# Rebalancing the output-gate projections of the second block: fewer fast-product groups, PSUM evacuation by copy for the plain groups, and a later start for the last modulation pass

A Trainium2 kernel in Tile, reviewed for correctness before it was run.

## The reference

~~~python
import jax, jax.numpy as jnp
from jax import lax
import numpy as np
D_MODEL = 2048
BATCH = 1
SEQ = 512
DEPTH = 1
PLE_DIM = 256
D_CONV = D_MODEL // 2
CONV_K = 3
D_REC = D_MODEL // 2
HG_HEAD_DIM = 128
HG_HEADS = D_REC // HG_HEAD_DIM
HG_VDIM = D_REC // HG_HEADS
CHUNK = 64
EPS = 1e-6
LB_FLOOR = 1e-30
IN_SPLITS = [D_CONV, D_CONV, D_CONV, D_CONV,
             D_REC, D_REC, D_REC, D_REC,
             D_MODEL, D_MODEL]
IN_COLS = sum(IN_SPLITS)
def rmsnorm(x, g):
    xf = x.astype(jnp.float32)
    y = xf * lax.rsqrt(jnp.mean(xf * xf, axis=-1, keepdims=True) + EPS)
    return (y * g.astype(jnp.float32)).astype(x.dtype)
def causal_dwconv3(u, w):
    up = jnp.pad(u, ((0, 0), (CONV_K - 1, 0), (0, 0)))
    s = u.shape[1]
    return up[:, 0:s] * w[0] + up[:, 1:s + 1] * w[1] + up[:, 2:s + 2] * w[2]
def hgrn2_chunked(q, k, v, log_f):
    bn, sn, h, kd = q.shape
    vd = v.shape[-1]
    n = sn // CHUNK
    def to_chunks(t):
        return t.reshape(bn, n, CHUNK, h, t.shape[-1]).transpose(1, 0, 3, 2, 4)
    qc, kc, vc, fc = to_chunks(q), to_chunks(k), to_chunks(v), to_chunks(log_f)
    causal = jnp.tril(jnp.ones((CHUNK, CHUNK), dtype=bool))[:, :, None]
    causal_f = causal.astype(jnp.float32)
    def step(state, inp):
        qn, kn, vn, fn = inp
        b = jnp.cumsum(fn, axis=2)
        inter = jnp.einsum('bhtk,bhkv->bhtv', qn * jnp.exp(b), state)
        diff = b[:, :, :, None, :] - b[:, :, None, :, :]
        decay = jnp.exp(jnp.where(causal, diff, 0.0)) * causal_f
        a = jnp.einsum('bhtk,bhtsk,bhsk->bhts', qn, decay, kn)
        o = inter + jnp.einsum('bhts,bhsv->bhtv', a, vn)
        b_last = b[:, :, -1:, :]
        state = (jnp.exp(b_last[:, :, 0, :])[..., None] * state
                 + jnp.einsum('bhsk,bhsv->bhkv', kn * jnp.exp(b_last - b), vn))
        return state, o
    s0 = jnp.zeros((bn, h, kd, vd), jnp.float32)
    _, o = lax.scan(step, s0, (qc, kc, vc, fc))
    return o.transpose(1, 0, 3, 2, 4).reshape(bn, sn, h, vd)
def first_inputs(seed: int = 0) -> dict:
    key = jax.random.key(seed)
    ks = jax.random.split(key, 16)
    f32 = jnp.float32
    nrm = lambda k, shp: jax.random.normal(k, shp, f32)
    return {
        "x": nrm(ks[0], (BATCH, SEQ, D_MODEL)),
        "p": nrm(ks[1], (DEPTH, BATCH, SEQ, PLE_DIM)),
        "norm_mix_g": 1.0 + 0.02 * nrm(ks[2], (DEPTH, D_MODEL)),
        "w_in": nrm(ks[3], (DEPTH, D_MODEL, IN_COLS)) * D_MODEL ** -0.5,
        "conv_w": nrm(ks[4], (DEPTH, CONV_K, D_CONV)) * CONV_K ** -0.5,
        "lb_param": 0.1 * nrm(ks[5], (DEPTH, D_REC)),
        "hg_norm_g": 1.0 + 0.02 * nrm(ks[6], (DEPTH, D_REC)),
        "w_a_out": nrm(ks[7], (DEPTH, D_CONV, D_MODEL)) * D_CONV ** -0.5,
        "w_b_out": nrm(ks[8], (DEPTH, D_REC, D_MODEL)) * D_REC ** -0.5,
        "w_o": nrm(ks[9], (DEPTH, D_MODEL, D_MODEL)) * D_MODEL ** -0.5,
        "ple_norm_g": 1.0 + 0.02 * nrm(ks[10], (DEPTH, D_MODEL)),
        "w_ple_gate": nrm(ks[11], (DEPTH, D_MODEL, D_MODEL)) * D_MODEL ** -0.5,
        "w_ple_proj": nrm(ks[12], (DEPTH, PLE_DIM, D_MODEL)) * PLE_DIM ** -0.5,
        "final_norm_g": 1.0 + 0.02 * nrm(ks[13], (D_MODEL,)),
    }
def first_block(x, p, norm_mix_g, w_in, conv_w, lb_param, hg_norm_g, w_a_out, w_b_out,
              w_o, ple_norm_g, w_ple_gate, w_ple_proj, final_norm_g):
    dt = x.dtype
    bn, sn, _ = x.shape
    lb_sm = jax.nn.softmax(lb_param.astype(jnp.float32), axis=0)
    lb_all = jnp.cumsum(lb_sm, axis=0) - lb_sm[0]
    split_idx = [int(s) for s in np.cumsum(IN_SPLITS)[:-1]]
    for i in range(DEPTH):
        h = rmsnorm(x, norm_mix_g[i])
        u = h @ w_in[i]
        c_g, b_g, xa, za, q, fl, iv, og, ga, gb = jnp.split(u, split_idx, axis=-1)
        ya = b_g * causal_dwconv3(c_g * xa, conv_w[i]) * jax.nn.silu(za)
        lb = jnp.clip(lb_all[i], 0.0, 1.0 - 1e-6)
        flf = fl.astype(jnp.float32)
        log_f = jnp.logaddexp(jnp.log(jnp.maximum(lb, LB_FLOOR)),
                              jnp.log1p(-lb) + jax.nn.log_sigmoid(flf))
        kk = (1.0 - lb) * jax.nn.sigmoid(-flf)
        hshape = (bn, sn, HG_HEADS, HG_HEAD_DIM)
        o = hgrn2_chunked(jax.nn.silu(q.astype(jnp.float32)).reshape(hshape),
                          kk.reshape(hshape),
                          iv.astype(jnp.float32).reshape(bn, sn, HG_HEADS, HG_VDIM),
                          log_f.reshape(hshape))
        o = o * lax.rsqrt(jnp.mean(o * o, axis=-1, keepdims=True) + EPS)
        o = o.reshape(bn, sn, D_REC) * hg_norm_g[i].astype(jnp.float32)
        yb = o.astype(dt) * jax.nn.silu(og)
        m = jax.nn.sigmoid(ga) * (ya @ w_a_out[i]) + jax.nn.sigmoid(gb) * (yb @ w_b_out[i])
        x = x + m @ w_o[i]
        gate = jax.nn.sigmoid(rmsnorm(x, ple_norm_g[i]) @ w_ple_gate[i])
        x = x + gate * (p[i] @ w_ple_proj[i])
    return rmsnorm(x, final_norm_g)
ATTN_WIDTH = D_MODEL // 2
HEAD_DIM_ATTN = 128
N_HEADS_ATTN = ATTN_WIDTH // HEAD_DIM_ATTN
DILATION_PATTERNS = ((128, 1), (512, 4), (2048, 16))
RET_WIDTH = D_MODEL // 2
N_HEADS_RET = 4
RET_V_DIM = RET_WIDTH // N_HEADS_RET
RET_QK_DIM = RET_V_DIM // 2
RET_CHUNK = 128
MIX_WIDTH = ATTN_WIDTH + RET_WIDTH
IN_SPLIT_SIZES = (ATTN_WIDTH, ATTN_WIDTH, ATTN_WIDTH, ATTN_WIDTH,
                  N_HEADS_RET * RET_QK_DIM, N_HEADS_RET * RET_QK_DIM, RET_WIDTH, RET_WIDTH)
IN_PROJ_WIDTH = sum(IN_SPLIT_SIZES)
IN_SPLIT_IDX = tuple(int(i) for i in np.cumsum(IN_SPLIT_SIZES)[:-1])
NORM_EPS = 1e-6
MASK_VALUE = -1e30
def rms_norm(x, g):
    xf = x.astype(jnp.float32)
    y = xf * lax.rsqrt(jnp.mean(xf * xf, axis=-1, keepdims=True) + NORM_EPS)
    return (y * g.astype(jnp.float32)).astype(x.dtype)
def alibi_slopes(n_heads):
    return jnp.exp2(-8.0 * (jnp.arange(n_heads, dtype=jnp.float32) + 1.0) / n_heads)
def dilated_window_attention(q, k, v, window, dilation, slopes):
    b, s, h, e = q.shape
    radius = window // (2 * dilation)
    blk = radius
    sub_len = s // dilation
    n_blk = -(-sub_len // blk)
    pad_len = n_blk * blk
    def to_sub(t):
        return t.reshape(b, sub_len, dilation, h, e)
    qs = jnp.pad(to_sub(q), ((0, 0), (0, pad_len - sub_len), (0, 0), (0, 0), (0, 0)))
    qb = qs.reshape(b, n_blk, blk, dilation, h, e)
    def key_windows(t):
        tp = jnp.pad(to_sub(t), ((0, 0), (blk, blk + pad_len - sub_len), (0, 0), (0, 0), (0, 0)))
        tb = tp.reshape(b, n_blk + 2, blk, dilation, h, e)
        return jnp.concatenate([tb[:, :-2], tb[:, 1:-1], tb[:, 2:]], axis=2)
    kw = key_windows(k)
    vw = key_windows(v)
    scores = jnp.einsum('bnirhe,bnjrhe->bnrhij', qb, kw).astype(jnp.float32)
    i_idx = jnp.arange(blk)[:, None]
    j_idx = jnp.arange(3 * blk)[None, :]
    rel = j_idx - blk - i_idx
    key_pos = jnp.arange(n_blk)[:, None] * blk + jnp.arange(3 * blk)[None, :] - blk
    valid = (key_pos >= 0) & (key_pos < sub_len)
    mask = (jnp.abs(rel) <= radius)[None] & valid[:, None, :]
    dist = (jnp.abs(rel) * dilation).astype(jnp.float32)
    bias = -slopes[:, None, None] * dist[None]
    scores = jnp.where(mask[None, :, None, None], scores + bias[None, None, None], MASK_VALUE)
    m = jnp.max(scores, axis=-1, keepdims=True)
    p = jnp.exp(scores - m)
    den = jnp.sum(p, axis=-1)
    o = jnp.einsum('bnrhij,bnjrhe->bnirhe', p, vw.astype(jnp.float32))
    o = o / den.transpose(0, 1, 4, 2, 3)[..., None]
    lse = (m[..., 0] + jnp.log(den)).transpose(0, 1, 4, 2, 3)
    o = o.reshape(b, pad_len, dilation, h, e)[:, :sub_len].reshape(b, s, h, e)
    lse = lse.reshape(b, pad_len, dilation, h)[:, :sub_len].reshape(b, s, h)
    return o, lse
def dilated_attention_mixture(q, k, v):
    slopes = alibi_slopes(q.shape[2])
    outs, lses = [], []
    for window, dilation in DILATION_PATTERNS:
        o, lse = dilated_window_attention(q, k, v, window, dilation, slopes)
        outs.append(o)
        lses.append(lse)
    w = jax.nn.softmax(jnp.stack(lses, axis=0), axis=0)
    o = jnp.sum(w[..., None] * jnp.stack(outs, axis=0), axis=0)
    return o.astype(v.dtype)
def retention_one_direction(q, k, v, log_gamma):
    b, s, h, dk = q.shape
    dv = v.shape[-1]
    c = RET_CHUNK
    n = s // c
    def chunk(t):
        return t.reshape(b, n, c, h, t.shape[-1]).transpose(1, 0, 3, 2, 4)
    qc, kc, vc = chunk(q), chunk(k), chunk(v)
    idx = jnp.arange(c, dtype=jnp.float32)
    rel = idx[:, None] - idx[None, :]
    lg = log_gamma[:, None, None]
    decay = jnp.where(rel[None] >= 0, jnp.exp(jnp.maximum(rel, 0.0)[None] * lg), 0.0).astype(q.dtype)
    xi = jnp.exp((idx[None] + 1.0) * log_gamma[:, None]).astype(q.dtype)[..., None]
    zeta = jnp.exp((c - 1.0 - idx[None]) * log_gamma[:, None]).astype(q.dtype)[..., None]
    g_chunk = jnp.exp(c * log_gamma).astype(q.dtype)[:, None, None]
    def step(state, inp):
        qi, ki, vi = inp
        inner = jnp.einsum('bhid,bhjd->bhij', qi, ki) * decay
        o = jnp.einsum('bhij,bhje->bhie', inner, vi) + jnp.einsum('bhid,bhde->bhie', qi, state) * xi
        state = state * g_chunk + jnp.einsum('bhjd,bhje->bhde', ki * zeta, vi)
        return state, o
    state0 = jnp.zeros((b, h, dk, dv), dtype=q.dtype)
    _, oc = lax.scan(step, state0, (qc, kc, vc))
    return oc.transpose(1, 0, 3, 2, 4).reshape(b, s, h, dv)
def bidirectional_retention(q, k, v, decay_logit_f, decay_logit_b):
    lg_f = jax.nn.log_sigmoid(decay_logit_f.astype(jnp.float32))
    lg_b = jax.nn.log_sigmoid(decay_logit_b.astype(jnp.float32))
    o_f = retention_one_direction(q, k, v, lg_f)
    o_b = jnp.flip(retention_one_direction(jnp.flip(q, 1), jnp.flip(k, 1), jnp.flip(v, 1), lg_b), 1)
    o = (o_f + o_b).astype(jnp.float32)
    o = o * lax.rsqrt(jnp.mean(o * o, axis=-1, keepdims=True) + NORM_EPS)
    return o.astype(v.dtype)
def hybrid_layer(x, c_act, g, w_ada, b_ada, w_in, w_out, dec_f, dec_b):
    b, s, _ = x.shape
    mod = c_act @ w_ada + b_ada
    shift, scale, gate = jnp.split(mod, 3, axis=-1)
    h = rms_norm(x, g) * (1.0 + scale[:, None]) + shift[:, None]
    proj = jnp.einsum('bsd,df->bsf', h, w_in)
    q_a, k_a, v_a, z_a, q_r, k_r, v_r, z_r = jnp.split(proj, IN_SPLIT_IDX, axis=-1)
    q_a = q_a.reshape(b, s, N_HEADS_ATTN, HEAD_DIM_ATTN) * (HEAD_DIM_ATTN ** -0.5)
    k_a = k_a.reshape(b, s, N_HEADS_ATTN, HEAD_DIM_ATTN)
    v_a = v_a.reshape(b, s, N_HEADS_ATTN, HEAD_DIM_ATTN)
    y_a = dilated_attention_mixture(q_a, k_a, v_a).reshape(b, s, ATTN_WIDTH)
    q_r = q_r.reshape(b, s, N_HEADS_RET, RET_QK_DIM)
    k_r = k_r.reshape(b, s, N_HEADS_RET, RET_QK_DIM) * (RET_QK_DIM ** -0.5)
    v_r = v_r.reshape(b, s, N_HEADS_RET, RET_V_DIM)
    y_r = bidirectional_retention(q_r, k_r, v_r, dec_f, dec_b).reshape(b, s, RET_WIDTH)
    y = jnp.concatenate([y_a * jax.nn.silu(z_a), y_r * jax.nn.silu(z_r)], axis=-1)
    out = jnp.einsum('bsf,fd->bsd', y, w_out)
    return x + gate[:, None] * out
def second_inputs(seed: int = 0) -> dict:
    key = jax.random.key(seed)
    ks = jax.random.split(key, 10)
    f32 = jnp.float32
    x = jax.random.normal(ks[0], (BATCH, SEQ, D_MODEL), f32)
    c = jax.random.normal(ks[1], (BATCH, D_MODEL), f32)
    norm_gain = 1.0 + 0.02 * jax.random.normal(ks[2], (DEPTH, D_MODEL), f32)
    w_ada = 0.5 * D_MODEL ** -0.5 * jax.random.normal(ks[3], (DEPTH, D_MODEL, 3 * D_MODEL), f32)
    b_ada = 0.02 * jax.random.normal(ks[4], (DEPTH, 3 * D_MODEL), f32)
    w_in = D_MODEL ** -0.5 * jax.random.normal(ks[5], (DEPTH, D_MODEL, IN_PROJ_WIDTH), f32)
    w_out = MIX_WIDTH ** -0.5 * jax.random.normal(ks[6], (DEPTH, MIX_WIDTH, D_MODEL), f32)
    gamma = 1.0 - jnp.exp2(-5.0 - jnp.arange(N_HEADS_RET, dtype=f32))
    base_logit = jnp.log(gamma) - jnp.log1p(-gamma)
    ret_decay_logit_f = base_logit[None] + 0.1 * jax.random.normal(ks[7], (DEPTH, N_HEADS_RET), f32)
    ret_decay_logit_b = base_logit[None] + 0.1 * jax.random.normal(ks[8], (DEPTH, N_HEADS_RET), f32)
    final_gain = 1.0 + 0.02 * jax.random.normal(ks[9], (D_MODEL,), f32)
    return {"x": x, "c": c, "norm_gain": norm_gain, "w_ada": w_ada, "b_ada": b_ada,
            "w_in": w_in, "w_out": w_out, "ret_decay_logit_f": ret_decay_logit_f,
            "ret_decay_logit_b": ret_decay_logit_b, "final_gain": final_gain}
def second_block(x, c, norm_gain, w_ada, b_ada, w_in, w_out, ret_decay_logit_f, ret_decay_logit_b, final_gain):
    c_act = jax.nn.silu(c)
    h = x
    for layer in range(DEPTH):
        h = hybrid_layer(h, c_act, norm_gain[layer], w_ada[layer], b_ada[layer], w_in[layer],
                         w_out[layer], ret_decay_logit_f[layer], ret_decay_logit_b[layer])
    return rms_norm(h, final_gain)
def setup_inputs(seed=0):
    out = dict(first_inputs(seed))
    for name, value in second_inputs(seed + 1).items():
        if name != "x":
            out[name + "_2"] = value
    return out
def reference(
    x, p, norm_mix_g, w_in, conv_w, lb_param, hg_norm_g, w_a_out, w_b_out, w_o, ple_norm_g,
    w_ple_gate, w_ple_proj, final_norm_g, c_2, norm_gain_2, w_ada_2, b_ada_2, w_in_2, w_out_2,
    ret_decay_logit_f_2, ret_decay_logit_b_2, final_gain_2,
):
    x = first_block(
        x, p, norm_mix_g, w_in, conv_w, lb_param, hg_norm_g, w_a_out, w_b_out, w_o, ple_norm_g,
        w_ple_gate, w_ple_proj, final_norm_g,
    )
    return second_block(
        x, c_2, norm_gain_2, w_ada_2, b_ada_2, w_in_2, w_out_2, ret_decay_logit_f_2,
        ret_decay_logit_b_2, final_gain_2,
    )
_drawn_inputs = setup_inputs
def setup_inputs(seed=0):
    import zlib
    import numpy as np
    out = dict(_drawn_inputs(seed))
    spreads = {}
    factors = {'norm_mix_g': 3.964,
     'hg_norm_g': 8.0,
     'ple_norm_g': 8.0,
     'final_norm_g': 2.703,
     'norm_gain_2': 8.0,
     'b_ada_2': 3.572,
     'final_gain_2': 2.844}
    for name, (base, spread) in spreads.items():
        noise = np.random.default_rng([zlib.crc32(name.encode()), seed]).standard_normal(out[name].shape)
        drawn = base * np.exp(spread * noise) if base else spread * noise
        out[name] = __import__('jax').numpy.asarray(drawn.astype(out[name].dtype))
    for name, factor in factors.items():
        out[name] = (out[name] * factor).astype(out[name].dtype)
    return out
~~~

## The kernel before

This version passed the check below.

Parts that the change does not touch are left out, as marked.

~~~python
from collections import deque
from contextlib import ExitStack
import numpy as np
import concourse.bass as bass
import concourse.masks as masks
import concourse.tile as tile
from concourse import mybir
F32 = mybir.dt.float32
F32R = mybir.dt.float32r
AF = mybir.ActivationFunctionType
ALU = mybir.AluOpType
P = 128
T = 512
D = 2048
NK = D // P
EPS = 1e-6
LB_FLOOR = 1e-30
HDIM = 128
QSCALE = HDIM ** -0.5
CHUNK = 64
TABW = 896
LEVELS = (4, 8, 16, 32, 64)
N_SLOT = 40
N_RAW = 4
LOOK_DMA = 4
LOOK_SPLIT = 2
N_FAST = 11
N_CONV = 0
FORMS_AT = 12
N_FAST2 = 4
FORMS2_AT = 0
N_WARM = 14
_VEC_COLS = {}
def _vec_layout():
    off = 0
    for name, n in (("g_mix", 16), ("cw0", 8), ("cw1", 8), ("cw2", 8), ("lb", 8), ("g_hg", 8), ("g_ple", 16),
                    ("g_f1", 16), ("g_2", 16), ("b_ada", 48), ("g_f2", 16), ("decf", 4), ("decb", 4)):
        _VEC_COLS[name] = (off, off + n)
        off += n
    return off
N_VEC = _vec_layout()
class Slab:
    def __init__(self, pool):
        self.pool = pool
        self.slots = deque(range(N_SLOT))
        self.halves = deque()
        self.where = {}
        self.count = 0
        self.relax = None
    def has(self, w=0, n=0):
        return len(self.slots) >= w + max(0, n - len(self.halves) + 1) // 2
    def _slot(self, dt):
        s = self.slots.popleft()
        self.count += 1
        return s, self.pool.tile([P, 2, T], dt, name=f"s{self.count}", tag=f"s{s}", bufs=1)
    def w(self, dt=F32):
        for _ in range(4000):
            if self.slots:
                break
            self.relax()
        s, t = self._slot(dt)
        self.where[id(t)] = (t, s, None, None)
        return t
    def n(self, dt=F32):
        for _ in range(4000):
            if self.slots or self.halves:
                break
            self.relax()
        if self.halves and (len(self.halves) >= 6 or len(self.slots) <= 6):
            s, z, t = self.halves.popleft()
        else:
            s, t = self._slot(F32)
            z = 0
            self.halves.append((s, 1, t))
        v = t[:, z, :] if dt == F32 else t[:, z, :].bitcast(dt)
        self.where[id(v)] = (v, s, z, t)
        return v
    def free(self, *ts):
        for t in ts:
            _, s, z, whole = self.where.pop(id(t))
            if z is None:
                self.slots.append(s)
                continue
            other = [h for h in self.halves if h[0] == s]
            if other:
                self.halves.remove(other[0])
                self.slots.append(s)
            else:
                self.halves.append((s, z, whole))
def build(tc, a, scratch):
    nc = tc.nc
    V, S, G, PE, SY = nc.vector, nc.scalar, nc.gpsimd, nc.tensor, nc.sync
    with ExitStack() as ctx:
        cpool = ctx.enter_context(tc.tile_pool(name="consts", bufs=1))
        spool = ctx.enter_context(tc.tile_pool(name="stream", bufs=3))
        slab_pool = ctx.enter_context(tc.tile_pool(name="slab", bufs=1))
        psum = ctx.enter_context(tc.tile_pool(name="psum", bufs=2, space=bass.MemoryType.PSUM))
        ctx.enter_context(tc.manual_schedule())
        A = Slab(slab_pool)
        seq = [0]
        def nm(s):
            seq[0] += 1
            return f"{s}_{seq[0]}"
        def ps(tag, bufs):
            return psum.tile([P, T], F32, name=nm("ps_" + tag), tag=tag, bufs=bufs)
        def ps_mm():
            return ps("mm", 4)
        def ps_sd():
            return ps("sd", 2)
        so_used = [0]
        def ps_so():
            so_used[0] += 1
            return ps("so", 2)
        def need_so(k):
            while so_used[0] + k > 2:
                yield
        def free_so(k):
            so_used[0] -= k
        side = deque()
        side2 = deque()
        post = deque()
        slow = deque()
        def tick(n_slow=1):
            for q in (side, side2, post) + (slow,) * n_slow:
                if q:
                    try:
                        next(q[0])
                    except StopIteration:
                        q.popleft()
        def relax():
            if not (side or side2 or post or slow):
                raise RuntimeError("no slots left and no background work to run")
            tick()
        A.relax = relax
        def drain(cond):
            for _ in range(4000):
                if cond():
                    return
                relax()
            names = [(g.gi_code.co_name, g.gi_frame.f_lineno) for q in (side, side2, post, slow) for g in q]
            raise RuntimeError(f"background work does not finish: {names}, {len(A.slots)} {len(A.halves)}")
        def f32(t):
            return t.bitcast(F32)
        vecs = cpool.tile([P, N_VEC], F32, name="vecs")
# ... lines 145 to 150 left out
        ident = cpool.tile([P, P], F32, name="ident")
        ones = cpool.tile([P, P], F32R, name="ones")
        eps_t = cpool.tile([P, 1], F32, name="eps_t")
        smask, lmask = A.n(), A.n()
        onem = cpool.tile([P, 8], F32, name="onem")
        floor = cpool.tile([P, 8], F32, name="floor")
        modp = cpool.tile([P, 192], F32, name="modp")
        mod = cpool.tile([P, 48], F32, name="mod")
        gv = cpool.tile([P, 16], F32, name="gv")
        shw = cpool.tile([P, 4], F32, name="shw")
        lgs = cpool.tile([P, 8], F32, name="lgs")
        tmp8 = cpool.tile([P, 5, 8], F32, name="tmp8")
        small = cpool.tile([P, 64], F32, name="small")
# ... lines 164 to 166 left out
        def pump_dma(upto):
            while state["dma"] < min(upto, len(chunks)):
                i = state["dma"]
                r = spool.tile([P, 1024], F32, name=f"raw{i}", tag="raw", bufs=N_RAW)
# ... lines 171 to 173 left out
        def pump_hi(upto):
            while state["hi"] < min(upto, len(chunks)):
# ... lines 176 to 178 left out
                hi = spool.tile([P, 1024], F32R, name=f"whi{i}", tag="whi", bufs=3)
                lo = spool.tile([P, 1024], F32R, name=f"wlo{i}", tag="wlo", bufs=3)
# ... lines 181 to 184 left out
                elif i == 0:
                    for z in range(4):
                        sl = slice(256 * z, 256 * z + 256)
                        prep_x(z)
                        S.activation(hi[:, sl], r[:, sl], AF.Copy)
                        V.tensor_tensor(lo[:, sl], r[:, sl], f32(hi)[:, sl], op=ALU.subtract)
                    state["lo"] = 1
                elif i == 1:
                    for z in range(2):
                        sl = slice(512 * z, 512 * z + 512)
                        S.activation(hi[:, sl], r[:, sl], AF.Copy)
                        V.tensor_tensor(lo[:, sl], r[:, sl], f32(hi)[:, sl], op=ALU.subtract)
                    state["lo"] = 2
                else:
                    S.activation(hi, r, AF.Copy)
        def pump_lo(upto):
            while state["lo"] < min(upto, len(chunks)):
# ... lines 202 to 213 left out
        def fast_hi(i):
            hi, lo, r = parts[i]
            S.activation(fast_view(hi[:, 0:768]), fast_view(r)[:, :, 128:512], AF.Copy)
        def fast_lo(i):
            steps[i] = [1, fast_gen(i)]
            next(steps[i][1])
        def fast_gen(i):
            hi, lo, r = parts[i]
# ... lines 222 to 231 left out
            V.tensor_tensor(s4[:, :, 3, :], s4[:, :, 2, :], a12, op=ALU.add)
            S.activation(th, t, AF.Copy)
            V.tensor_tensor(fast_view(lo[:, 0:768]), fast_view(r)[:, :, 128:512], fast_view(f32(hi)[:, 0:768]),
                            op=ALU.subtract)
# ... lines 236 to 241 left out
        def pump_sums(i, n):
            if i in fast:
                pump_lo(i + 1)
                while steps[i][0] < n:
                    steps[i][0] += 1
                    next(steps[i][1], None)
        def chunk(i, last_half=True):
            pump_lo(i + 1)
# ... lines 250 to 291 left out
        ALLT = (slice(None), slice(0, T))
# ... lines 293 to 316 left out
        def group_fast(name, g, act, tact, odd, last):
            banks = [ps("sd", 2), ps("sd", 2), ps("so", 2), ps("so", 2)] if odd else [ps_mm() for _ in range(4)]
            R = [None] + [banks[n][:, c:c + 256] for n, c in ((2, 0), (0, 0), (3, 0), (1, 0), (1, 256), (2, 256),
# ... lines 320 to 355 left out
        def combine_gen(R, R27, R45, R3b, use):
# ... lines 357 to 359 left out
            le, ri = slice(0, 256), slice(256, 512)
            S.activation(x[:, le], R[1], AF.Copy)
            yield
            V.tensor_tensor(x[:, ri], R[6], x[:, le], op=ALU.subtract)
# ... lines 364 to 380 left out
        def run_fast(name, g, act, tact, use, last=False):
            prod = group_fast(name, g, act, tact, parity[0] == 1, last)
            parity[0] = 1 - parity[0]
            drain(lambda: not post)
            post.append(combine_gen(*prod, use))
        def fast_forms_gen(act, tact):
            for k in range(8):
# ... lines 388 to 402 left out
                for z in range(2):
                    S.activation(hi[:, z, :], t[z], AF.Copy)
                yield
                for z in range(2):
# ... lines 407 to 452 left out
        def split_hi(dst, src, scale=None):
            if scale is None:
                S.activation(dst[:, 0, :], src, AF.Copy)
            else:
                S.activation(dst[:, 0, :], src, AF.Copy, scale=scale)
        def split_lo(dst, src, scale=None):
            if scale is None:
# ... lines 460 to 536 left out
        order = (12, 13, 14, 15, 24, 25, 26, 27)
        plan_w("w_in2", [(g, 4) for g in order[:8 - N_FAST2]])
        fast_from = len(chunks)
        plan_w("w_in2", [(g, 4) for g in order[8 - N_FAST2:]])
        fast.update(range(fast_from, len(chunks)))
        plan_dual("w_out", 0, 1, 4)
# ... lines 543 to 551 left out
        r = raws[0] = spool.tile([P, 1024], F32, name="raw0", tag="raw", bufs=N_RAW)
# ... lines 553 to 575 left out
        R0 = cpool.tile([P, T], F32, name="R0")
# ... lines 577 to 597 left out
        def start_gen():
# ... lines 599 to 622 left out
            spread(b, acc, 4)
            S.activation(R0, b, AF.Copy)
            A.free(acc)
            hold["r"] = True
# ... lines 627 to 650 left out
        def rec_pre(c):
            F = c["F"]
# ... lines 653 to 665 left out
        def rec_gen(c, pr, j):
# ... lines 667 to 671 left out
            KK, QQ, VT, B = c["KK"], c["QQ"], c["V"], c["F"]
# ... lines 673 to 676 left out
            E = {}
# ... lines 678 to 696 left out
            EB, KE, QB = A.n(), A.n(), A.n()
# ... lines 698 to 718 left out
            KT = KE
            S.activation(KT, bt, AF.Copy)
            level_b(16)
            yield from need(n=1)
# ... lines 723 to 736 left out
            ST = A.w()
# ... lines 738 to 748 left out
            AT = A.n()
            M = A.w()
# ... lines 751 to 788 left out
            A.free(AT, QB, ST)
            post.append(rec_post(c, j, hd, ob))
            if j == 1:
                A.free(B, KK, QQ[0], QQ[1])
                if pr % 2 == 1:
                    A.free(*VT)
        def rec_post(c, j, hd, ob):
# ... lines 796 to 798 left out
            O = A.n()
            S.activation(O, ob, AF.Copy)
            sq = A.n()
            S.activation(sq, ob, AF.Square)
# ... lines 803 to 807 left out
            R = sq
# ... lines 809 to 816 left out
        def evac_fl_gen(c, pr, b):
            F, KK = A.w(), A.w()
# ... lines 819 to 831 left out
        def evac_v(b):
            VT = [A.w(), A.w()]
            for m in range(4):
                S.activation(VT[m // 2][:, m % 2, :], b[m], AF.Copy)
            return VT
        def evac_q_gen(c, b):
            QQ = [A.w(), A.w()]
# ... lines 839 to 879 left out
        def first_pair(c, b0, b1):
# ... lines 881 to 886 left out
            A.free(*b0, *b1)
        post.append(first_pair(c, b0, b1))
        values = evac_v(group_wide("w_v", 0, h_act, wait_act(h_act)))
        c.update(V=values)
# ... lines 891 to 988 left out
        def ple_proj(g):
            drain(lambda: len(act_p) == 2)
            w = chunk(take("w_proj", g)[0])
            for m in range(4):
# ... lines 993 to 998 left out
                if m % 2 == 0:
                    S.activation(o, b, AF.Copy)
                else:
                    V.tensor_copy(o, b)
# ... lines 1003 to 1012 left out
        def conv3(pr, u):
            t = [A.n(), A.n()]
            for j in range(2):
                S.activation(t[j], u[j], AF.Copy, scale=vec("cw2", 2 * pr + j))
            yield
            for j in range(2):
# ... lines 1019 to 1055 left out
        for pr in range(N_CONV):
            b = group_fm("w_in", pr, h_act)
            u = []
            for j in range(2):
                t = A.n()
                S.activation(t, b[j], AF.Copy)
                u.append(t)
            b = group_fm("w_in", 8 + pr, h_act)
# ... lines 1064 to 1155 left out
        for g in range(8):
# ... lines 1157 to 1164 left out
            for j in range(2):
                V.tensor_tensor(gb[j], b[j], gb[j], op=ALU.mult)
            post.append(mix_gen(g, ga, gb))
        A.free(*ya_act)
        A.free(*yb_act)
# ... lines 1170 to 1201 left out
        for g in range(8):
# ... lines 1203 to 1206 left out
            for j in range(2):
                V.tensor_tensor(xs[j], xs[j], b[j], op=ALU.add)
            post.append(residual_gen(g, xs))
            if g < 4:
                ple_proj(g)
        A.free(*m_act)
        R1 = A.n()
        def norm_gen(dst, n, scale):
# ... lines 1215 to 1219 left out
            A.free(sums[n])
        post.append(norm_gen(R1, 2, 1.0 / D))
        x2g_act = [None] * 16
        def gate_gen(g, ts, xs, pp):
# ... lines 1224 to 1248 left out
        for g in range(8):
# ... lines 1250 to 1253 left out
            if g == 0:
                drain(lambda: not side and not post)
            ts = times(b, R1)
            for t in ts:
                S.activation(t, t, AF.Sigmoid)
            post.append(gate_gen(g, ts, xs, pp))
        A.free(*x1_act)
        A.free(R1)
        def run(gen):
            try:
                while True:
                    next(gen)
            except StopIteration as e:
                return e.value
# ... lines 1268 to 1270 left out
        def h2_gen():
# ... lines 1272 to 1290 left out
            spread(b2, sums[1], 4)
            S.activation(rho, b2, AF.Copy)
            hold["rho"] = True
            spread(b1, sums[0], 4)
            S.activation(R2, b1, AF.Copy)
            A.free(sums[0], sums[1])
            yield
            prev = deque()
            for k in range(18):
# ... lines 1300 to 1311 left out
                if k > 1:
# ... lines 1313 to 1316 left out
                    if k % 2 == 1:
                        yield
        post.append(h2_gen())
        left2 = []
        def leave2(banks):
# ... lines 1322 to 1342 left out
        side.append(shifted())
        def r2_gen():
            yield
            dec = vecs[:, _VEC_COLS["decf"][0]:_VEC_COLS["decb"][1]]
            mn, ab, lo, hi, s_ = (tmp8[:, i, :] for i in range(5))
            V.tensor_scalar(mn, dec, 0.0, None, op0=ALU.min)
            S.activation(ab, dec, AF.Abs)
            S.activation(lo, ab, AF.Sigmoid, scale=-1.0)
            S.activation(hi, ab, AF.Sigmoid)
            V.scalar_tensor_tensor(out=hi, in0=hi, scalar=2.0, in1=lo, op0=ALU.mult, op1=ALU.add)
            V.reciprocal(hi, hi)
            V.tensor_tensor(s_, lo, hi, op=ALU.mult)
            V.tensor_tensor(hi, s_, s_, op=ALU.mult)
            V.tensor_scalar(lo, hi, 1.0 / 19, 1.0 / 17, op0=ALU.mult, op1=ALU.add)
            for d_ in (15, 13, 11, 9, 7, 5, 3, 1):
                V.tensor_tensor(lo, lo, hi, op=ALU.mult)
                V.tensor_scalar(lo, lo, 1.0 / d_, None, op0=ALU.add)
            V.tensor_tensor(lo, lo, s_, op=ALU.mult)
            V.scalar_tensor_tensor(out=lgs, in0=lo, scalar=-2.0, in1=mn, op0=ALU.mult, op1=ALU.add)
        side.append(r2_gen())
        def table(i):
            t = A.w()
            v = t.rearrange("p a b -> p (a b)")
            SY.dma_start(v[:, 0:TABW], a["tabs"][:, i, :])
            return t, v[:, 0:TABW]
        absd, absd_v = table(0)
        lnc, lnc_v = table(1)
        def att_gen(c, pr):
            ka, qa, va = c["k"], c["q"], c["v"]
            for j in range(2):
                hd = 2 * pr + j
                yield from need(w=1, n=4)
                tb = A.w()
                tv = tb.rearrange("p a b -> p (a b)")
                V.scalar_tensor_tensor(out=tv[:, 0:TABW], in0=absd_v, scalar=-(2.0 ** -(hd + 1)), in1=lnc_v,
                                       op0=ALU.mult, op1=ALU.add)
                pt = []
                def soft(i, b):
                    t = A.n()
                    o = 16 * j + 4 * i
                    mx, ng, sm, ri = (small[:, o + z:o + z + 1] for z in range(4))
                    V.tensor_tensor_reduce(out=t, in0=b, in1=tv[:, 384 - 128 * i:896 - 128 * i], scale=1.0,
                                           scalar=-3e38, op0=ALU.add, op1=ALU.max, accum_out=mx)
                    V.tensor_scalar(ng, mx, -1.0, None, op0=ALU.mult)
                    S.activation(t, t, AF.Exp, bias=ng, accum_out=sm)
                    V.reciprocal(ri, sm)
                    V.tensor_scalar(t, t, ri, None, op0=ALU.mult)
                    pt.append(t)
                prev = None
                for i in range(4):
                    b = ps_sd()
                    sl = (slice(None), slice(i * 128, i * 128 + 128))
                    mm3(b, (qa[j][:, 0, :], qa[j][:, 1, :]), (ka[j][:, 0, :], ka[j][:, 1, :]), sl, ALLT, True, True)
                    if prev is not None:
                        yield from need(n=1)
                        soft(i - 1, prev)
                    prev = b
                    yield
                yield from need(n=1)
                soft(3, prev)
                A.free(tb)
                post.append(att_post(c, j, hd, pt))
                yield
            A.free(*ka, *qa)
        def att_post(c, j, hd, pt):
            yield
            yield from need_so(1)
            ob = ps_so()
            prev = None
            for s in range(5):
                if s < 4:
                    yield from need(w=1)
                    b = ps_sd()
                    for i in range(4):
                        PE.transpose(b[:, i * 128:i * 128 + 128], pt[i][:, s * 128:s * 128 + 128], ident)
                if prev is not None:
                    d, sp = prev
                    v = values_of(c["v"], sp, 256 * (hd // 2 % 2) + 128 * j)
                    mm3(ob, v, (d[:, 0, :], d[:, 1, :]), slice(None), ALLT, sp == 0, sp == 3)
                    A.free(d)
                if s < 4:
                    d = A.w(F32R)
                    split2(d, b)
                    prev = (d, s)
                yield
            A.free(*pt)
            yield from need(n=1)
            O = A.n()
            S.activation(O, ob, AF.Copy)
            free_so(1)
            SY.dma_start(scratch["o"][hd], O)
            A.free(O)
            if hd % 4 == 3:
                A.free(*c["v"][0], *c["v"][1])
        def split_tm(b):
            hi, lo = [A.w(F32R), A.w(F32R)], [A.w(F32R), A.w(F32R)]
            for m in range(4):
                S.activation(hi[m // 2][:, m % 2, :], b[m], AF.Copy)
                V.tensor_tensor(lo[m // 2][:, m % 2, :], b[m], f32(hi[m // 2])[:, m % 2, :], op=ALU.subtract)
            return hi, lo
        def values_of(vt, s, c0):
            return tuple(t[s // 2][:, s % 2, c0:c0 + 128] for t in vt)
        def split_fm(b, scale=None):
            out = []
            for j in range(2):
                d = A.w(F32R)
                split2(d, b[j], scale)
                out.append(d)
            return out
        for pr in range(4):
            if pr == 1:
                slow.append(ada_gen(128, 192))
            q = split_fm(group_fm("w_in2", 0 + pr, h2_act), QSCALE) if pr else q0
            k = split_fm(group_fm("w_in2", 4 + pr, h2_act)) if pr else k0
            if pr % 2 == 0:
                v = split_tm(group_wide("w_v2", pr // 2, h2_act, None if pr else wait_act(h2_act)))
            side.append(att_gen(dict(q=q, k=k, v=v), pr))
        rtabs = {}
        def rtab_gen():
            yield from need(w=0)
            A.free(absd, lnc)
            for i, n in enumerate(("rp", "rn", "wt")):
                while not A.has(w=1):
                    yield
                rtabs[n] = table(2 + i)
            yield
        side.append(rtab_gen())
        def ret_gen(hd, qt, kt, v):
            yield from need(w=2)
            gt = A.w()
            gtv = gt.rearrange("p a b -> p (a b)")[:, 0:TABW]
            V.tensor_scalar(gtv, rtabs["rp"][1], lgs[:, hd:hd + 1], None, op0=ALU.mult)
            V.scalar_tensor_tensor(out=gtv, in0=rtabs["rn"][1], scalar=lgs[:, 4 + hd:5 + hd], in1=gtv,
                                   op0=ALU.mult, op1=ALU.add)
            S.activation(gtv, gtv, AF.Exp)
            yield
            V.tensor_tensor(gtv, gtv, rtabs["wt"][1], op=ALU.mult)
            yield
            q = (qt[:, 0, :], qt[:, 1, :])
            k = (kt[:, 0, :], kt[:, 1, :])
            yield from need_so(2)
            ob = [ps_so(), ps_so()]
            prev = None
            for s in range(5):
                if s < 4:
                    b = ps_sd()
                    mm3(b, k, q, (slice(None), slice(s * 128, s * 128 + 128)), ALLT, True, True)
                if prev is not None:
                    d, sp = prev
                    for z in range(2):
                        mm3(ob[z], values_of(v, sp, 256 * (hd % 2) + 128 * z), (d[:, 0, :], d[:, 1, :]),
                            slice(None), ALLT, sp == 0, sp == 3)
                    A.free(d)
                if s < 4:
                    yield from need(n=1, w=1)
                    t = A.n()
                    V.tensor_tensor(t, b, gtv[:, 384 - 128 * s:896 - 128 * s], op=ALU.mult)
                    d = A.w(F32R)
                    split2(d, t)
                    A.free(t)
                    prev = (d, s)
                yield
            A.free(gt, qt, kt)
            if hd % 2 == 1:
                A.free(*v[0], *v[1])
            post.append(ret_post(hd, ob))
        done = [0]
        def ret_post(hd, ob):
            yield from need(n=4)
            O = [A.n(), A.n()]
            sq = [A.n(), A.n()]
            for z in range(2):
                S.activation(O[z], ob[z], AF.Copy)
                S.activation(sq[z], O[z], AF.Square)
            free_so(2)
            V.tensor_tensor(sq[0], sq[0], sq[1], op=ALU.add)
            yield
            b = yield from bcast_sum(sq[0])
            yield
            yield from rsqrt_gen(sq[1], b, 1.0 / 256)
            yield
            for z in range(2):
                V.tensor_tensor(O[z], O[z], sq[1], op=ALU.mult)
                SY.dma_start(scratch["o"][8 + 2 * hd + z], O[z])
            A.free(*O, *sq)
            done[0] += 1
        for hp in range(2):
            rq = split_fm(group_fm("w_in2", 16 + hp, h2_act))
            rk = split_fm(group_fm("w_in2", 18 + hp, h2_act), QSCALE)
            v = split_tm(group_wide("w_v2", 2 + hp, h2_act))
            for j in range(2):
                side.append(ret_gen(2 * hp + j, rq[j], rk[j], v))
        y_act = [None] * 16
        t2_act = []
        stored = [False] * 8
        def z_gen(i, zs, os, eng):
            sgs = [A.n(), A.n()]
            for j in range(2):
                S.activation(sgs[j], zs[j], AF.Sigmoid)
                V.tensor_tensor(sgs[j], zs[j], sgs[j], op=ALU.mult)
            yield
            for j in range(2):
                eng.tensor_tensor(sgs[j], os[j], sgs[j], op=ALU.mult)
                SY.dma_start(scratch["y"][2 * i + j], sgs[j])
            A.free(*sgs, *os)
            stored[i] = True
            yield
        def z_fast(i):
            def use(ts):
                yield from need(n=4)
                os = [load_n(scratch["o"][2 * i + j]) for j in range(2)]
                zg = z_gen(i, ts, os, G)
                next(zg)
                A.free(*ts)
                yield
                yield from zg
            return use
        def y2_gen():
            loads, parts_ = deque(), deque()
            for n in range(10):
                if n < 8:
                    while not stored[n]:
                        yield
                    yield from need(n=2, w=2)
                    loads.append([load_n(scratch["y"][2 * n + z]) for z in range(2)])
                if n > 1:
                    for z, (t, d) in enumerate(parts_.popleft()):
                        split_lo(d, t)
                        A.free(t)
                        y_act[2 * (n - 2) + z] = d
                if 0 < n < 9:
                    parts_.append([])
                    for t in loads.popleft():
                        yield from need(w=1)
                        d = A.w(F32R)
                        split_hi(d, t)
                        parts_[-1].append((t, d))
                yield
        def free_tabs():
            while done[0] < 4:
                yield
            for n in rtabs:
                A.free(rtabs[n][0])
        slow.append(free_tabs())
        for i, g in enumerate(order[:8 - N_FAST2]):
            if i == FORMS2_AT:
                strips.clear()
                side2.append(fast_forms_gen(h2_act, t2_act))
            os = [load_n(scratch["o"][2 * i + j]) for j in range(2)]
            b = group_fm("w_in2", g, h2_act)
            zg = z_gen(i, b, os, V)
            next(zg)
            post.append(zg)
        parity[0] = 0
        for i in range(8 - N_FAST2, 8):
            if i == 7:
                side2.append(y2_gen())
            drain(lambda: done[0] == 4)
            run_fast("w_in2", order[i], h2_act, t2_act, z_fast(i), i == 7)
        H = T // 2
        x4 = []
        S.activation(small[:, 0:1], eps_t, AF.Sqrt)
        res3 = [None] * 8
        def third_residual(g):
            xs = load_pair(scratch["x2"], g)
            yield
            yield
            for j in range(2):
                V.scalar_tensor_tensor(out=xs[j], in0=xs[j], scalar=vec("g_f1", 2 * g + j), in1=R2,
                                       op0=ALU.mult, op1=ALU.mult)
            x4.append(A.w())
            res3[g] = xs
        def gated(g, j, b, xs, sl):
            k = 2 * g + j
            V.scalar_tensor_tensor(out=x4[g][:, j, sl], in0=b, scalar=mod[:, 32 + k:33 + k], in1=xs[j][:, sl],
                                   op0=ALU.mult, op1=ALU.add)
        def out_gen(g):
            sqs = [square(x4[g][:, j, :]) for j in range(2)]
            yield
            for j in range(2):
                S.activation(x4[g][:, j, :], x4[g][:, j, :], AF.Copy, scale=vec("g_f2", 2 * g + j))
            add_up(3, sqs)
        def full_group(g, b):
            for j in range(2):
                gated(g, j, b[j], res3[g], slice(0, T))
            A.free(*res3[g])
            post.append(out_gen(g))
        post.extend(third_residual(g) for g in range(3))
        full_group(1, dual("w_out", 0, 1, y_act, wait_act(y_act), lambda b: full_group(0, b))[1])
        for g in range(2, 6):
            for n in (1, 2) if g == 5 else (1,):
                post.append(third_residual(g + n))
            full_group(g, group_fm("w_out", g, y_act))
        R4 = small[:, 60:64]
        def half_group(h, g, gi):
            hs = slice(h * H, h * H + H)
            banks = [ps_mm(), ps_mm()]
            for ci in range(4):
                cid = cur[0]
                cur[0] += 1
                assert cid == plan_half[h] + 4 * gi + ci
                for q in range(4):
                    w = chunk(cid, q > 1)
                    kt = 4 * ci + q
                    x = (y_act[kt][:, 0, :], y_act[kt][:, 1, :])
                    for m in range(2):
                        c = q * 256 + m * 128
                        if (h, g) == (1, 7):
                            mm3(banks[m][:, 0:H], w, x, (slice(None), slice(c, c + 128)), (slice(None), hs),
                                kt == 0, kt == 15)
                            continue
                        PE.matmul(banks[m].rearrange("p (a b) -> p a b", a=2), w[0][:, c:c + 128],
                                  y_act[kt][:, :, hs], start=kt == 0, stop=False)
                        PE.matmul(banks[m][:, 0:H], w[1][:, c:c + 128], x[0][:, hs], start=False, stop=kt == 15)
                tick()
            return banks
        last = []
        def half_tail(h, g, xs, banks, sqs):
            hs = slice(h * H, h * H + H)
            for j in range(2):
                gated(g, j, banks[j][:, 0:H], xs, hs)
            if (h, g) != (1, 7):
                for j in range(2):
                    k = 2 * g + j
                    V.scalar_tensor_tensor(out=x4[g][:, j, hs], in0=banks[j][:, H:T], scalar=mod[:, 32 + k:33 + k],
                                           in1=x4[g][:, j, hs], op0=ALU.mult, op1=ALU.add)
            if h == 1:
                A.free(*xs)
            if (h, g) == (1, 7):
                last.append(A.w())
                for j in range(2):
                    V.tensor_scalar(last[0][:, j, hs], x4[g][:, j, hs], vec("g_f2", 2 * g + j), None, op0=ALU.mult)
            yield
            for j in range(2):
                sq = A.n()
                S.activation(sq[:, 0:H], x4[g][:, j, hs], AF.Square)
                sqs.append(sq)
            if (h, g) != (1, 7):
                for j in range(2):
                    S.activation(x4[g][:, j, hs], x4[g][:, j, hs], AF.Copy, scale=vec("g_f2", 2 * g + j))
            yield
            if g == 6:
                for j in range(2):
                    V.tensor_tensor(sums[3][:, hs], sums[3][:, hs], sqs[j][:, 0:H], op=ALU.add)
                    A.free(sqs[j])
                sqs.clear()
        def finish(sqs):
            b = ps_sd()
            row_sums(b, [sums[3][:, 0:H]] + [sq[:, 0:H] for sq in sqs], 2)
            r = R4[:, 0:2]
            S.activation(r, b[:, 0:2], AF.Sqrt, bias=eps_t, scale=1.0 / D)
            V.reciprocal(r, r)
            diagonal(sqs[0], r, 2)
            yield
            b = ps_sd()
            spread(b, sqs[0], 2)
            rb = b[:, None, 0:H].to_broadcast([P, 2, H])
            for g in range(7, -1, -1):
                o = x4[g][:, :, 0:H]
                V.tensor_tensor(o, o, rb, op=ALU.mult)
                SY.dma_start(a["out"][0][:, 2 * g:2 * g + 2, :], o)
                if g % 2 == 0:
                    yield
            A.free(*sqs)
        def finish_turned(sqs):
# ... lines 1708 to 1728 left out
            for n in range(4):
                o = A.w()
                S.activation(o[:, 0, :], turned[0, n], AF.Copy, scale=r[:, 0:1])
                V.tensor_scalar(o[:, 1, :], turned[1, n], r[:, 1:2], None, op0=ALU.mult)
                SY.dma_start(rows[:, :, 512 * n:512 * n + 512], o)
        for h in range(2):
            sqs = []
            for gi, g in enumerate((6, 7)):
                banks = half_group(h, g, gi)
                drain(lambda: not post)
                (side, side2)[h].append(half_tail(h, g, res3[g], banks, sqs))
            (side, side2)[h].append((finish, finish_turned)[h](sqs))
        drain(lambda: not (side or side2))
SCRATCH = {"pp": (P, 16, T), "ya": (8, P, T), "yb": (8, P, T), "sga": (P, 16, T), "sgb": (P, 16, T), "x1": (P, 16, T),
# ... lines 1743 to 1796 left out
def kernel(**inputs):
# ... lines 1798 to 1801 left out
    args = {n: nc.dram_tensor(n, v.shape, mybir.dt.from_np(v.dtype), kind="ExternalInput").ap()
            for n, v in arrays.items()}
    args["out"] = nc.dram_tensor("out", (2, P, 16, T // 2), F32, kind="ExternalOutput").ap()
    with tile.TileContext(nc) as tc:
        with tc.tile_pool(name="scratch", bufs=1, space=bass.MemoryType.DRAM) as dpool:
            scratch = {n: dpool.tile(list(s), F32, name="scr_" + n, tag="scr_" + n) for n, s in SCRATCH.items()}
# ... lines 1808 to 1812 left out
~~~

## The change

The eight gate groups of the second block are split between ordinary projections and a seven-product fast form. This version runs five ordinary groups and three fast ones. An ordinary group now copies its two PSUM banks to SBUF at once and leaves the sigmoid, the products and the store to background work, so the matmul banks come free sooner. The last third of the modulation product starts one attention pair later, which keeps its loads away from the busiest stretch.

~~~diff
--- before.py
+++ after.py
@@ -26,9 +26,9 @@
 LOOK_SPLIT = 2
 N_FAST = 11
 N_CONV = 0
 FORMS_AT = 12
-N_FAST2 = 4
+N_FAST2 = 3
 FORMS2_AT = 0
 N_WARM = 14
 _VEC_COLS = {}
 def _vec_layout():
@@ -1449,9 +1449,9 @@
                 split2(d, b[j], scale)
                 out.append(d)
             return out
         for pr in range(4):
-            if pr == 1:
+            if pr == 2:
                 slow.append(ada_gen(128, 192))
             q = split_fm(group_fm("w_in2", 0 + pr, h2_act), QSCALE) if pr else q0
             k = split_fm(group_fm("w_in2", 4 + pr, h2_act)) if pr else k0
             if pr % 2 == 0:
@@ -1546,8 +1546,15 @@
                 SY.dma_start(scratch["y"][2 * i + j], sgs[j])
             A.free(*sgs, *os)
             stored[i] = True
             yield
+        def z_plain(i, zs, os):
+            yield from need(n=2)
+            zg = z_gen(i, zs, os, V)
+            next(zg)
+            A.free(*zs)
+            yield
+            yield from zg
         def z_fast(i):
             def use(ts):
                 yield from need(n=4)
                 os = [load_n(scratch["o"][2 * i + j]) for j in range(2)]
@@ -1589,11 +1596,12 @@
                 strips.clear()
                 side2.append(fast_forms_gen(h2_act, t2_act))
             os = [load_n(scratch["o"][2 * i + j]) for j in range(2)]
             b = group_fm("w_in2", g, h2_act)
-            zg = z_gen(i, b, os, V)
-            next(zg)
-            post.append(zg)
+            zs = [A.n(), A.n()]
+            for j in range(2):
+                S.activation(zs[j], b[j], AF.Copy)
+            post.append(z_plain(i, zs, os))
         parity[0] = 0
         for i in range(8 - N_FAST2, 8):
             if i == 7:
                 side2.append(y2_gen())
~~~

## The check

The check is the build for the chip, then a run in the instruction-level simulator with its race detector on. The run must end, and the outputs must be finite and agree with the reference within bounds. The ways it can end:

A. it passes
B. a data race: two accesses to the same memory (SBUF, PSUM or DRAM) that nothing orders, a PSUM bank conflict among them
C. a semaphore race: a wait that different increments can meet, or an increment or clear that is not ordered with a wait and can change what the wait sees
D. deadlock or hang: instructions wait on each other for ever, whether the build finds the cycle, the simulator stops, or the run times out
E. NaN or inf turns up in an output or on the way
F. wrong values: finite, but they differ from the reference by more than the check allows
G. a read of memory that was never written or still holds another tile's data, or an access out of bounds
H. the build refuses the kernel: no space, an operand or instruction that the hardware rules do not allow, or a check of the builder such as low-precision accumulation
I. the chip stops the program with an error

## The review, before the run

**Planning.** Both `plan_w` calls and both execution loops derive from `8 - N_FAST2`. Five plain groups and three fast groups are therefore planned and consumed in one order. `fast.update(range(fast_from, len(chunks)))` follows automatically. Safe.

**`z_plain` data path.** `S.activation(zs[j], b[j], AF.Copy)` reads PSUM and writes an fp32 half slot, and all bank reads are issued before the next group. `z_gen` then reads SBUF. `A.free(*zs)` comes after `next(zg)`, which has already issued both the sigmoid and the product. `z_gen` itself frees only `sgs` and `os`, so nothing is freed twice. `stored[i]` is still set, which `y2_gen` needs. Values are unchanged, and one group fewer goes through the fast form. Safe.

**Slots.** A queued plain group used to hold `os` and `sgs`, four halves, and needed nothing more. It now holds `os` and `zs`, four halves, and waits in `need(n=2)` for one more slot. This hold-and-wait is new. `ret_gen` already waits for two whole slots and `ret_post` for four halves in the same stretch, so one slot is a weaker demand. If the visible widths suggest 16 slots for `h2_act`, about 16 for the fast forms, three tables and one for small holdings, about four of 40 remain. That is tight but enough for one group to progress and release three slots.

**Read of `scratch["o"]` at i = 4.** This group (24) needs `o[8]` and `o[9]`, which `ret_post` of retention head 0 writes. It used to be a fast group, loaded after `drain(lambda: done[0] == 4)`. Now it loads in the plain loop, with no such drain. If head 0 were not yet issued, the load would read unwritten DRAM. Head 0 joins `side` after the first retention pass. Sixteen chunks of the second pass and sixteen of groups 0 to 3 follow before the load. `ret_gen` needs about eight steps and `ret_post` fewer than ten. Even with attention posts in front, one tick per chunk about suffices, and allocations that relax add ticks. Only head 0 is needed, not all four. Probably safe, but by schedule rather than by a guard.

**PSUM banks of the last fast group.** Parity starts at 0, so groups 5, 6 and 7 run even, odd, even. Group 7 now uses four `mm` banks where it used `sd` and `so`. Its `combine_gen` is still queued when `dual("w_out", ...)` allocates `mm` tiles. Tile makes those matmuls wait for the reads, so there is no race. A cycle would need a weight split on ScalarE or VectorE, waiting for a `whi` or `wlo` buffer, to stand ahead of the remaining combine reads. Three weight buffers and a lookahead of two leave about one chunk for ScalarE and about one and a half for VectorE. The only ScalarE bank read shown is the first step; the visible next one is on VectorE. `wait_act(y_act)` cannot pass the last columns until group 7 is stored. In the first block `N_FAST = 11` is odd too, so if parity starts at 0 there, a fast run already ends on `mm` banks in the version that passed. This is the place that deserves the least trust.

**`mod[:, 32:48]`.** `gated` reads it with no drain on `slow`. The later start loses the eight chunks of pair 1. At four chunks per narrow group and eight per wide, 56 chunks remain before the gate groups and 32 within them, 88 against 64 units in `ada_gen(128, 192)`. Drains add more ticks. `free_tabs` queues behind it, but must wait for `done[0] == 4` anyway.

**Other.** `need_so` counts are unchanged. Odd group 6 uses `sd` and `so` only after the drain on retention. The activation copies are legal from PSUM to SBUF. Cross-engine ordering is derived by Tile.

Chances: A 60%, B 2%, C 1%, D 19%, E 2%, F 3%, G 9%, H 3%, I 1%.

Forecast: A.

## The result

The version deadlocked.

~~~text
DeadlockException: Deadlock detected!
Tile whi407_20137 (needed by I-20139, InstActivation from kernel.py::199) is waiting for a slot of tag 'whi' of pool 'stream' (bufs=3); all of that tag's slots are held by whi404_19955, whi405_20021, whi406_20092.
Tile ps_mm_474_20089 (needed by I-20100, InstMatmult from kernel.py::289) is waiting for a slot of tag 'mm' of pool 'psum' (bufs=4); all of that tag's slots are held by ps_mm_469_19815, ps_mm_470_19816, ps_mm_472_19818, ps_mm_473_20088.
Tile raw411_20205 (needed by I-20206, InstDMACopy from kernel.py::171) is waiting for a slot of tag 'raw' of pool 'stream' (bufs=4); all of that tag's slots are held by raw407_20024, raw408_20095, raw409_20140, raw410_20172.
If the tiles on a line above must be live at the same time, raise bufs= for their tag or give some of them another tag.
  line 1813, in kernel: with tile.TileContext(nc) as tc:
~~~

## The repair

A later version passed the same check. Against the failing version:

~~~diff
--- before.py
+++ after.py
@@ -1595,19 +1595,19 @@
             if i == FORMS2_AT:
                 strips.clear()
                 side2.append(fast_forms_gen(h2_act, t2_act))
             os = [load_n(scratch["o"][2 * i + j]) for j in range(2)]
             b = group_fm("w_in2", g, h2_act)
             zs = [A.n(), A.n()]
             for j in range(2):
                 S.activation(zs[j], b[j], AF.Copy)
             post.append(z_plain(i, zs, os))
-        parity[0] = 0
+        parity[0] = N_FAST2 % 2
         for i in range(8 - N_FAST2, 8):
             if i == 7:
                 side2.append(y2_gen())
             drain(lambda: done[0] == 4)
             run_fast("w_in2", order[i], h2_act, t2_act, z_fast(i), i == 7)
         H = T // 2
         x4 = []
         S.activation(small[:, 0:1], eps_t, AF.Sqrt)
         res3 = [None] * 8
~~~

## Why

**The fault.** `parity[0] = 0` stayed fixed while `N_FAST2` went from 4 to 3. `run_fast` passes `parity[0] == 1` as `odd` and flips it each time. `group_fast` takes two `sd` and two `so` banks when odd, and all four `mm` banks otherwise. Before, groups 4 to 7 ran even, odd, even, odd, so the last one used `sd` and `so`. Now groups 5 to 7 run even, odd, even, so group 7 ends on all four `mm` banks.

`run_fast` issues the previous group's combination with `drain(lambda: not post)`, then only queues its own: `post.append(combine_gen(*prod, use))`. Nothing drains group 7's before `dual("w_out", ...)`, whose first matmuls need `mm` banks.

**Reading the message.** Four consecutive PSUM names, 469 to 472, fit one `[ps_mm() for _ in range(4)]`; the three printed have ids 19815, 19816 and 19818. The next name is 473, at 20088. An `sd`/`so` group would have taken four names from the same counter, so group 6 cannot lie between. Holder and waiter are therefore group 7 and the `w_out` product after it.

Bank 471 alone has been released. It is `banks[2]`, which carries `R[1]` and `R[6]`, the first two bank reads shown in `combine_gen`. Its slot went to 473. Banks 469, 470 and 472 still await later steps of `combine_gen`.

**The cycle, in code order.** Group 7's banks come first, then 474 with its first write I-20100, then the activation I-20139 (line 199, `S.activation(hi, r, AF.Copy)`).
- TensorE stops at I-20100, because three old banks are not yet released and 473 holds the fourth slot.
- I-20139 on ScalarE needs a `whi` slot. `whi404` to `whi406` are held, evidently for matmuls at or after I-20100.
- The remaining bank reads are issued in small steps from `post`, so they fall behind I-20139, or depend on work behind it.

The `raw411` line is a consequence: `raw407` cannot be released until I-20139 has read it.

The ids fit a count by chunks. `whi405`/`raw407`, `whi406`/`raw408` and `whi407`/`raw409` appear in pairs, one pair per chunk. `whi406` (20092) directly follows the new banks, so `whi407` comes one chunk later. The combination's ScalarE reads had about one chunk before I-20139.

**The repair.** `parity[0] = N_FAST2 % 2` starts at 1, giving odd, even, odd. Group 7 is on `sd` and `so` again. The `mm` banks were last used by group 6, whose combination is fully issued by the drain inside group 7's `run_fast`, before any `w_out` matmul. This cures the order rather than silencing the check, and it ends on `odd` for any `N_FAST2`. It is the only difference from the failing version. `z_plain`, the copies to `zs`, the move to `pr == 2` and `N_FAST2 = 3` all remain in the version that passed, so none of them is a fault by itself.

**Not settled.** Lines 364 to 380 are left out, so which read of 469, 470 or 472 was stuck, and on which engine, is not shown. The body of `dual` and its number of ticks per chunk are left out as well. Draining `post` before `dual` might also break the cycle (not run).

## On a chip

The build refused the program, so nothing reached a chip. If the same order were emitted with semaphore waits, it would hang rather than give wrong numbers: the Trainium skill's PSUM page describes the ScalarE and VectorE queues as strict FIFO, and its page on debugging hangs names unsatisfiable waits as a cause of hangs. No chip run is shown.

## The review in hindsight

The review found the right place. It worked out that group 7 "now uses four `mm` banks where it used `sd` and `so`", described the cycle through the weight splits, and called it the place deserving the least trust. It gave D 19% and still chose A.

The step that went wrong was how the suspicion was closed. The review counted "about one chunk for ScalarE" and never set that against the combination's length. The printed part of `combine_gen` has a `yield` between the read of `R[1]` and the read of `R[6]`, and both lie in `banks[2]`. Two steps thus empty one bank of four, and no drain stands between `post.append(combine_gen(...))` and `dual`.

It then leaned on "if parity starts at 0 there, a fast run already ends on `mm` banks in the version that passed". The first block's starting parity and what follows its last fast group are in lines left out, so this closed nothing. That most of the combination was also left out was a reason to keep D open, not a reason to pass.

The remark that "The only ScalarE bank read shown is the first step" was true, but it was used as reassurance about reads that could not be seen.

## What to carry to other kernels

When a trip count changes in a loop that alternates between two buffer sets, work out which set the last trip uses and what the next code allocates from it. If the last trip's reads are only queued as background work, check that they are issued before the next writer of that set. Compare the number of steps they need with the number the lookahead allows before an in-order engine blocks. A similar pattern elsewhere is no evidence unless its starting state and the code that follows it are visible.
